# A change to a kernel

A Trainium2 kernel in raw Bass. Each change is traced through the code before it is run; then its result is given, and at the end why.

## The inputs

From the reference program:

~~~python
D_MODEL = 1024
BATCH = 1
SEQ = 256
DEPTH = 2
CHUNK = 128
N_SGU_GROUPS = 8
SGU_WIDTH = D_MODEL
SGU_GROUP = SGU_WIDTH // N_SGU_GROUPS
DIFF_HEAD_DIM = 64
N_DIFF_HEADS = D_MODEL // (2 * DIFF_HEAD_DIM)
DIFF_QK_WIDTH = N_DIFF_HEADS * 2 * DIFF_HEAD_DIM
DIFF_V_WIDTH = N_DIFF_HEADS * 2 * DIFF_HEAD_DIM
Q_BLOCK = 128
ROPE_THETA = 10000.0
N_BRANCH = 2
IN_WIDTH = 2 * SGU_WIDTH + 2 * DIFF_QK_WIDTH + DIFF_V_WIDTH + N_BRANCH * D_MODEL
SPLITS = [SGU_WIDTH, 2 * SGU_WIDTH, 2 * SGU_WIDTH + DIFF_QK_WIDTH,
          2 * SGU_WIDTH + 2 * DIFF_QK_WIDTH,
          2 * SGU_WIDTH + 2 * DIFF_QK_WIDTH + DIFF_V_WIDTH]
D_FF = 2816
ALPHA = (2.0 * DEPTH) ** 0.25
BETA = (8.0 * DEPTH) ** -0.25
LN_EPS = 1e-5
DEPTH_2 = 1
GRID_W = 64
CTX_LEN = 256
NA_HEADS = 8
NA_HEAD_DIM = 64
NA_WIN_ROWS = 8
NA_WIN_COLS = 16
GLA_HEADS = 4
GLA_DK = 64
GLA_DV = 128
GLA_GATE_RANK = 16
GLA_GATE_TAU = 16.0
GLA_LOG_ALPHA_MIN = -1.0
GLA_CHUNK = 64
N_MOD = 6
NORM_EPS = 1e-6
def setup_inputs(seed=0):
    out = dict(first_inputs(seed))
    for name, value in second_inputs(seed + 1).items():
        if name != "x":
            out[name + "_2"] = value
    return out
def setup_inputs(seed=0):
    import zlib
    import numpy as np
    out = dict(_drawn_inputs(seed))
    spreads = {}
    factors = {'gate_b': 8.0,
     'sgu_ln_g': 8.0,
     'sgu_ln_b': 8.0,
     'sgu_b': 8.0,
     'lam': 3.629,
     'diff_ln_g': 8.0,
     'b_mod_2': 2.829,
     'norm1_g_2': 5.413,
     'norm2_g_2': 3.695,
     'na_q_norm_g_2': 8.0,
     'na_k_norm_g_2': 8.0,
     'na_rpb_2': 8.0,
     'gla_norm_g_2': 8.0}
    for name, (base, spread) in spreads.items():
        noise = np.random.default_rng([zlib.crc32(name.encode()), seed]).standard_normal(out[name].shape)
        drawn = base * np.exp(spread * noise) if base else spread * noise
        out[name] = __import__('jax').numpy.asarray(drawn.astype(out[name].dtype))
    for name, factor in factors.items():
        out[name] = (out[name] * factor).astype(out[name].dtype)
    return out
~~~

## The kernel

This version passes the check below. Parts that the changes do not touch are left out, as marked.

~~~python
import math
from contextlib import ExitStack
import numpy as np
import concourse.bass as bass
from concourse import mybir
F32 = mybir.dt.float32
F32R = mybir.dt.float32r
ALU = mybir.AluOpType
ACTF = mybir.ActivationFunctionType
AX = mybir.AxisListType
D = 1024
T = 256
# ... lines 13 to 15 left out
LN_EPS = 1e-5
RMS_EPS = 1e-6
NEG = -1e30
MODS = ({10: (0, 0, 0), 12: (0, 0, 1)}, {10: (1, 3, 0), 12: (1, 3, 1)},
        {6: (2, 5, 0), 8: (2, 5, 1), 12: (2, 6, 0), 14: (2, 6, 1)}, {10: (3, 9, 0), 12: (3, 9, 1)})
# ... lines 21 to 29 stand in the diff
    c = np.zeros((128, C_ALL), np.float32)
    p = np.arange(128)
    c[:, C_ID:C_ID + 128] = np.eye(128)
    c[:, C_CM + 128:C_CM + 256] = np.where(p[None, :] <= p[:, None], 0.0, NEG)
    pos = np.arange(T, dtype=np.float32)
    inv = (np.float32(10000.0) ** (-np.arange(0, 64, 2, dtype=np.float32) / np.float32(64))).astype(np.float32)
# ... lines 36 to 42 stand in the diff
    c[:, C_COSG:C_COSG + T] = np.cos(ang)
    c[:, C_SING:C_SING + T] = np.sin(ang) * np.where(p % 32 < 16, -1.0, 1.0)[:, None]
    c[p ^ 16, C_PERMG + p] = 1.0
    c[:, C_SCAN:C_SCAN + 768] = 1.0
    c[:, [C_SCAN + i for i in (0, 64, 128, 192, 256, 512, 576, 640, 704)]] = 0.0
# ... lines 48 to 57 left out
class Signal:
    def __init__(self, sem):
        self.sem, self.n, self.value = sem, 0, {}
    def did(self, *names, by=1):
        self.n += by
        for name in names:
            self.value[name] = self.n
        return self.sem
# ... lines 66 to 71 left out
class Engine:
    def __init__(self, e):
        self.e, self.past, self.counting = e, {}, isinstance(e, Nobody)
    def wait_ge(self, signal, name):
        value = 1 if self.counting else signal.value[name]
        if self.past.get(signal, 0) < value:
            self.e.wait_ge(signal.sem, value)
            self.past[signal] = value
class Ring:
    def __init__(self, n):
        self.n, self.i, self.freed, self.slot, self.before = n, -1, [()] * n, {}, {}
    def use(self, name, *freed_by):
        self.i = (self.i + 1) % self.n
        self.slot[name], self.before[name] = self.i, self.freed[self.i]
        self.freed[self.i] = freed_by
# ... lines 87 to 233 left out
    at, held, turn = {}, set(), [4]
# ... lines 235 to 237 left out
        at[name] = turn[0] % 8
# ... lines 239 to 244 left out
        held.update(at[name] for name in names)
# ... lines 246 to 288 left out
def program(nc, I, out):
    ctx = ExitStack()
    def sb(stack, name, shape, dt=F32):
        return stack.enter_context(nc.sbuf_tensor(name, list(shape), dt))
    def shifted(stack, name, n):
        room = sb(stack, name, [128, n * T + 64], F32R)
        return lambda by: room[:, by:by + n * T].rearrange("p (k c) -> p k c", k=n)
    def some(stack, name, n, shape, dt=F32):
        return [sb(stack, f"{name}{i}", shape, dt) for i in range(n)]
    def signal(name):
        return Signal(ctx.enter_context(nc.semaphore(name)))
    with ctx:
# ... lines 301 to 305 left out
        CST, ROWS, TAB, GB, CXIN, C2IN, WAIN, NMIN, STORED = [signal("s_" + n) for n in (
            "cst", "rows", "tables", "gb", "ctx", "c2", "wa", "nm", "stored")]
        XIN = [signal(f"s_x{i}") for i in range(2)]
        FIRST = [signal(f"s_first{i}") for i in range(2)]
# ... lines 310 to 320 stand in the diff
        modc = sb(ctx, "modc", [128, 48, 2])
        raw = some(ctx, "raw", 3, [128, 2048])
        whi = some(ctx, "whi", 4, [128, 1024 + 64], F32R)
        wlo = some(ctx, "wlo", 4, [128, 1024 + 64], F32R)
# ... lines 325 to 327 left out
        sel = sb(ctx, "sel", [128, 4])
# ... lines 329 to 338 left out
        ident = cst[:, C_ID:C_ID + 128]
# ... lines 340 to 345 left out
        XTh, XTl, MXh, MXl = room_h(MOVES), room_l(MOVES), room_h(STANDS), room_l(STANDS)
        csa = sb(xst, "csa", [128, C_FIRST - C_SHARED])
        st6 = sb(xst, "st6", [128, 2, 2, 6])
        mv = sb(xst, "mv", [128, 2, 2])
# ... lines 350 to 356 stand in the diff
        with ExitStack() as st:
            ffn1 = ffn_bufs(st, "ffn1")
            sums1 = some(st, "sums1", 2, [128, 512])
        with ExitStack() as st:
            SG = sb(st, "SG", [128, 8, T])
            Q = sb(st, "Q", [128, 8, T])
# ... lines 363 to 369 stand in the diff
            OS = some(st, "OS", 2, [128, 2, 128])
            sv = some(st, "sv", 2, [128, 32])
        V = XTf[:, :, :].rearrange("p k t -> p (k t)").rearrange("p (t c) -> p t c", t=2)
        HAh, HAl, HBh, HBl = HCh[:, :, 0:T], HCl[:, :, 0:T], HCh[:, :, T:512], HCl[:, :, T:512]
# ... lines 374 to 379 left out
        ev = some(xst, "ev", 4, [128, T])
        with ExitStack() as st:
            ffn3 = ffn_bufs(st, "ffn3")
            sums3 = some(st, "sums3", 2, [128, 512])
        xst.close()
        st = ExitStack()
        c2 = sb(st, "c2", [128, C_IN - C_FIRST])
        rb = c2[:, 0:T]
        tmp = some(st, "tmp", 4, [128, T])
        QNT = sb(st, "QNT", [128, 4, T])
        KNT = sb(st, "KNT", [128, 4, 512])
        V2 = sb(st, "V2", [128, 4, 512])
# ... lines 392 to 425 left out
        st.close()
        FFN = [ffn1, ffn1, ffn1, ffn3, ffn4]
        SUMS = [sums1, sums1, sums1, sums3]
        def cc(a, n):
            return c2[:, a - C_FIRST:a - C_FIRST + n]
# ... lines 431 to 440 left out
        def lo_part(n):
            a, b, at = chunks[parts[n][0]][3][parts[n][1]][2:]
            return wlo[n % 4][:, at:at + a * b].rearrange("p (k c) -> p k c", k=a)
        def raw_whole(c):
# ... lines 445 to 459 stand in the diff
        evr = Ring(4)
        for j in (1, 0):
            for k in range(8):
                evr.use((j, k), (XLO, ("two", j, k)))
        ntr = Ring(3)
        for n in range(2):
            ntr.use(("qg", n), (P2, ("rotq", n)))
        for t in range(2):
            ntr.use(("q", t), (TURN, ("q", t)))
        for n in range(2):
            ntr.use(("kg", n), (P2, ("rotk", n)))
        for t in (2, 3):
            ntr.use(("k", t), (TURN, ("k", t)))
        for h in range(4):
            ntr.use(("at", h), (P2, ("at", h)))
        t2r = Ring(4)
        for n in range(2):
            t2r.use(("uq", n), (P2, ("rotq", n)))
        for n in range(2):
            t2r.use(("uk", n), (P2, ("rotk", n)))
        for h in range(4):
            t2r.use(("og", h), (XLO, ("og", h)))
# ... lines 482 to 489 left out
        def chunk_here(q, c, j=None):
            if c:
                q.wait_ge(RAW[c % 3], c)
            else:
                q.wait_ge(FIRST[j], j)
# ... lines 495 to 499 left out
        def part_free(q, n):
            if n >= 4:
                q.wait_ge(MM, ("w", n - 4))
        def ring_free(q, ring, name):
            for signal_, done in ring.before[name]:
                q.wait_ge(signal_, done)
        def first_block_gone(q):
            q.wait_ge(MM, ("vg", 3))
# ... lines 508 to 511 left out
        def linear_attention_gone(q):
# ... lines 513 to 515 left out
            q.wait_ge(SMALL, "o")
            q.wait_ge(A2, ("kn", 3))
        def sync(e):
            q = Engine(e)
            def load(c):
# ... lines 521 to 525 left out
                elif c >= 3:
                    q.wait_ge(MOD, ("whole", c - 3))
                src, nk, width, _ = chunks[c]
                dst = raw[c % 3][:, 0:nk * width].rearrange("p (k c) -> p k c", k=nk)
                e.dma_start(dst, src).then_inc(RAW[c % 3].did(c, by=16), 16)
            def load_first(j):
                src, nk, width, hs = chunks[0]
                dst = raw[0][:, 0:nk * width].rearrange("p (k c) -> p k c", k=nk)
                cs = hs[j][1]
                e.dma_start(dst[:, :, cs], src[:, :, cs]).then_inc(FIRST[j].did(j, by=16), 16)
            def load_bias(h):
                rpb = I["na_rpb_2"]
                for j in range(2):
                    src = bass.AP(rpb.tensor, rpb.offset + h * 465 + (5 - j) * 31 - 48, [[1, 64], [31, 6], [1, 64]])
                    e.dma_start(BT[64 * j:64 * j + 64, h, :, :], src).then_inc(BIAS[h].did(h, by=16), 16)
            def store(c):
                q.wait_ge(A2, ("out", c))
                e.dma_start(out[0, :, c * 256:(c + 1) * 256].rearrange("(t p) c -> p t c", p=128),
                            OUT[:, :, c * 256:(c + 1) * 256]).then_inc(STORED.did(c, by=16), 16)
            e.dma_start(cst[:, :], I["cst"][:, 0:C_SHARED]).then_inc(CST.did(0, by=16), 16)
            for t in range(2):
                e.dma_start(X[:, t, :], I["x"][0, t * 128:(t + 1) * 128, :]).then_inc(XIN[t].did(t, by=16), 16)
# ... lines 548 to 563 left out
            q.wait_ge(STORED, 3)
        def tensor(e):
            q, w = Engine(e), Weights(chunks, parts, whole, on_dve)
            emptied = {b: () for b in range(8)}
            def empty(b):
                for signal_, done in emptied[b]:
                    q.wait_ge(signal_, done)
            def gemm_a(o, X, *names, n=None, nk=8, k0=0, w0=0, nc_=128, first=True, last=True, back=True, ready=None, coming=None):
# ... lines 572 to 574 left out
                if coming:
# ... lines 576 to 586 left out
                    m.then_inc(MM.did(("w", n), *names), 1)
# ... lines 588 to 600 left out
                m.then_inc(MM.did(*names), 1)
            def gemm_b(name, nparts, nk, X, tiles, banks, width, ready=None, tail=4, between=None):
                def product(n, p, ti, t, names):
# ... lines 604 to 618 left out
                    if names:
                        m.then_inc(MM.did(*names), 1)
# ... lines 621 to 636 left out
                    if between and t != tiles[-1]:
                        between()
            def xt(k):
                return XTh[:, k, :], XTl[:, k, :]
            def xt_b(k, t):
# ... lines 642 to 647 stand in the diff
                    empty(b)
                    for j in range(4):
                        k = 4 * c + j
                        m = e.transpose(bank[b][:, j * 128:(j + 1) * 128], X[:, t, k * 128:(k + 1) * 128], ident)
                    m.then_inc(TURN.did(("x", s, t, c)), 1)
# ... lines 653 to 661 left out
            def modulation(g, i):
                b = 7
                q.wait_ge(DMD, ("sums", g))
                q.wait_ge(PST, "sel")
                empty(b)
                for j in range(4):
                    for m in range(2):
                        at = 2 * m if g < 4 else 0
# ... lines 670 to 675 stand in the diff
                if h == 0:
                    empty(3)
                    q.wait_ge(AMD, ("silu", 1))
                chunk_here(q, c)
# ... lines 680 to 682 left out
                m.then_inc(MOD.did(("whole", c), ("mod", g)), 1)
            def mod_columns(g, b, m):
                q.wait_ge(AMD, ("row", g))
                q.wait_ge(TAB, "cmb")
                for j in range(4):
                    mm = e.matmul(bank[b][:, 2 * j:2 * j + 2], spare[0:m, j * 128:(j + 1) * 128], cmb[0:m, :], start=True, stop=True)
                mm.then_inc(MOD.did(("columns", g)), 1)
# ... lines 690 to 729 left out
            def turn_rows():
                q.wait_ge(ROWS, "rows")
                e.transpose(bank[7][:, 0:128], rows, ident).then_inc(TURN.did("rows"), 1)
                emptied[7] = ((AMD, "cols"),)
            def mixer(l):
                s = 3 * l + 1
                calls = [0]
                def turn_ws():
# ... lines 738 to 740 left out
                    q.wait_ge(PMX, ("ws", l))
                    for b in range(2):
                        empty(b)
                        for j in range(4):
                            m = e.transpose(bank[b][:, j * 128:(j + 1) * 128], ws[:, 4 * b + j, :], ident)
                        m.then_inc(TURN.did(("ws", l, b)), 1)
                        emptied[b] = ((AMX, ("ws", l, b)),)
                ready = x_ready(s)
# ... lines 749 to 768 stand in the diff
                    q.wait_ge(AMX, ("ws", l, 1))
                    empty(b)
                    for g in (2 * g2, 2 * g2 + 1):
                        for t in range(2):
                            o = (g % 2) * 256 + t * 128
                            m = e.matmul(bank[b][:, o:o + 128], V[:, t, g * 128:(g + 1) * 128], wsT[:, g, :], start=True, stop=True)
                    m.then_inc(SMALL.did(("sgu", l, g2)), 1)
                    emptied[b] = ((DMX, ("sg", l, 2 * g2 + 1)),)
                for n in range(8):
                    b = n % 4
# ... lines 779 to 786 stand in the diff
                def scores(h):
                    q.wait_ge(PMX, ("rot", l, 8 + h))
                    for m in range(2):
                        b, r = 4 + m, slice(64 * m, 64 * m + 64)
                        empty(b)
                        e.matmul(bank[b][:, 0:256], Q[r, h, 128:256], K[r, h, :], start=True, stop=True)
                        e.matmul(bank[b][:, 256:384], Q[r, h, 0:128], K[r, h, 0:128], start=True, stop=True).then_inc(
                            SMALL.did(("s", l, h, m)), 1)
                        emptied[b] = ((DAT, ("max", l, h, m)),)
                def turn_p(h):
                    q.wait_ge(DAT, ("p", l, h))
                    empty(6)
                    for j in range(3):
                        m = e.transpose(bank[6][:, j * 128:(j + 1) * 128], P[h % 2][:, 0, j * 128:(j + 1) * 128], ident)
                    m.then_inc(TURN.did(("p", l, h)), 1)
                    emptied[6] = ((AAT, ("p", l, h)),)
                def values(h):
                    A_, hs = AT[h % 2], slice(h * 128, (h + 1) * 128)
                    q.wait_ge(AAT, ("p", l, h))
                    q.wait_ge(AMX, ("val", l, 1, 1))
# ... lines 807 to 812 left out
                def turn_o(h):
# ... lines 814 to 817 left out
                    m.then_inc(TURN.did(("o", l, h)), 1)
# ... lines 819 to 863 left out
            def modulated(j, k2, b):
# ... lines 865 to 869 left out
                m.then_inc(TURN.did(("two", j, k2)), 1)
                emptied[b] = ((D2, ("two", j, 2 * k2 + 1)),)
            def second():
# ... lines 873 to 879 left out
                def between():
# ... lines 881 to 888 left out
                    if calls[0] == 3:
                        for k2 in range(4):
# ... lines 891 to 896 left out
                            m.then_inc(TURN.did(("tf", k2)), 1)
# ... lines 898 to 1155 left out
                def finish(c):
# ... lines 1157 to 1163 left out
                    m.then_inc(TURN.did(("out", c)), 1)
# ... lines 1165 to 1182 left out
            q.wait_ge(DMX, "zero")
            warm(5)
            q.wait_ge(CST, 0)
            for t in range(2):
                q.wait_ge(XIN[t], t)
# ... lines 1188 to 1202 left out
        def scalar(e):
# ... lines 1204 to 1210 left out
            def turn_x(s, t):
                for c in range(2):
                    b = (0, 1, 2, 0)[2 * t + c]
                    q.wait_ge(TURN, ("x", s, t, c))
                    e.activation(XTh[:, 4 * c:4 * c + 4, t * 128:(t + 1) * 128], bank[b][:, :].rearrange("p (k c) -> p k c", k=4),
                                 ACTF.Copy).then_inc(XHI.did(("x", s, t, c)), 1)
            def mod_row(g):
                q.wait_ge(MOD, ("mod", g))
                q.wait_ge(MOD, ("columns", g - 1))
                e.activation(spare[0:2, :], bank[3][0:2, :], ACTF.Copy).then_inc(AMD.did(("row", g)), 1)
            def ffn_up(i, at):
                Hh, _, S, Hf = FFN[i]
                for f in range(0, NF, 2):
# ... lines 1224 to 1226 left out
                    for j in range(2):
# ... lines 1228 to 1230 left out
                        q.wait_ge(MM, ("up", i, k))
# ... lines 1232 to 1238 left out
            def turn_rows():
                q.wait_ge(TURN, "rows")
# ... lines 1241 to 1257 left out
            def mixer(l):
                calls = [0]
                def turn_ws():
                    calls[0] += 1
                    if calls[0] == 5:
                        for b in range(2):
                            q.wait_ge(TURN, ("ws", l, b))
                            e.activation(wsT[:, 4 * b:4 * b + 4, :], bank[b][:, :].rearrange("p (a b) -> p a b", a=4), ACTF.Copy).then_inc(
                                AMX.did(("ws", l, b)), 1)
                w.pass_b(8, 3, turn_ws)
                for t in range(2):
                    if t:
                        w.more(3)
# ... lines 1271 to 1281 stand in the diff
                for n in range(8):
                    w.pass_by(1)
                    q.wait_ge(MM, ("u", l, n))
                    ring_free(q, tm[l], ("g", n))
                    e.activation(mtmp[tm[l].slot["g", n]][:, :], bank[n % 4][:, 0:T], ACTF.Gelu).then_inc(AMX.did(("u", l, n)), 1)
                    if n:
                        high("ha", HAh, n - 1, mtmp[tm[l].slot["g", n - 1]], ("a", l, n - 1))
                high("ha", HAh, 7, mtmp[tm[l].slot["g", 7]], ("a", l, 7))
                w.pass_b(8, 2)
                for t in range(2):
                    if t:
                        w.more(3)
                    q.wait_ge(MM, ("val", l, t))
                    for c in range(2):
                        e.activation(VAL[:, t, c * 512:(c + 1) * 512], bank[4 + 2 * t + c][:, :], ACTF.Copy).then_inc(
                            AMX.did(("val", l, t, c)), 1)
                q.wait_ge(DMX, ("lam", l, 1))
                e.activation(lp[:, 2:4], lp[:, 0:2], ACTF.Exp).then_inc(AMX.did(("lam", l)), 1)
# ... lines 1300 to 1306 left out
                def turn_p(h):
                    q.wait_ge(TURN, ("p", l, h))
                    if h >= 2:
                        q.wait_ge(SMALL, ("o", l, h - 2))
                    e.activation(AT[h % 2][:, :], bank[6][:, 0:384], ACTF.Copy).then_inc(AAT.did(("p", l, h)), 1)
                def squares(h):
                    v = sv[h % 2]
                    q.wait_ge(SMALL, ("o", l, h))
                    if h >= 2:
                        q.wait_ge(TURN, ("o", l, h - 2))
# ... lines 1317 to 1319 left out
                def high_o(h):
                    q.wait_ge(TURN, ("o", l, h))
                    q.wait_ge(DMX, ("dg", l))
                    e.activation(HBh[:, h, :], bank[3][:, 256:512], ACTF.Copy, scale=lamv[:, 1:2]).then_inc(XHI.did(("hb", l, h)), 1)
# ... lines 1324 to 1333 left out
                for n in range(16):
                    w.pass_by(1)
                    q.wait_ge(MM, ("gate", l, n))
                    q.wait_ge(DMX, ("gbh", l))
                    q.wait_ge(DMX, ("sg", l, 7))
                    e.activation(G[:, n, :], bank[n % 3][:, 0:T], ACTF.Tanh, bias=gbh[:, n:n + 1], scale=0.5).then_inc(
# ... lines 1340 to 1358 left out
            def context():
                calls = [0]
                q.wait_ge(CXIN, 0)
# ... lines 1362 to 1368 left out
            def second():
# ... lines 1370 to 1374 left out
                def between():
# ... lines 1376 to 1379 left out
                    if calls[0] == 3:
                        for k2 in range(4):
                            q.wait_ge(TURN, ("tf", k2))
# ... lines 1383 to 1386 left out
                q.wait_ge(MM, ("vg", 0))
                first_block_gone(q)
                for ti, t in enumerate((2, 3, 0, 1)):
                    q.wait_ge(MM, ("vg", ti))
                    e.activation(VG[:, t, :], bank[ti][:, :], ACTF.Copy).then_inc(A2.did(("vg", ti)), 1)
                for n in range(2):
                    w.pass_by(1)
                    q.wait_ge(MM, ("qg", n))
# ... lines 1395 to 1407 left out
                def headturn(name, t, dst, scale):
# ... lines 1409 to 1413 left out
                    e.activation(o, bank[B2["turn" + name, t]][:, :].rearrange("p (j r c) -> p j r c", j=4, r=2), ACTF.Copy,
                                 scale=scale).then_inc(A2.did((name + "n", t)), 1)
# ... lines 1416 to 1600 left out
        def vector(e):
# ... lines 1602 to 1608 left out
            def sum_up(c):
# ... lines 1610 to 1612 left out
                if h == 0 and g:
                    q.wait_ge(MOD, ("columns", BEFORE[g]))
# ... lines 1615 to 1632 left out
            def mod_columns(g, b):
                q.wait_ge(MOD, ("columns", g))
                e.tensor_copy(modc[:, 4 * g:4 * g + 4, :], bank[b][:, 0:8].rearrange("p (a b) -> p a b", b=2)).then_inc(DMD.did(g), 1)
            def ffn_up(i, scale, at):
                Hh, Hl, S, Hf = FFN[i]
                for f in range(0, NF, 2):
# ... lines 1639 to 1641 left out
                    for j in range(2):
# ... lines 1643 to 1648 left out
                        e.scalar_tensor_tensor(Hf[s][:, :], S[s][:, :], scale, bank[b][:, T:2 * T], ALU.mult, ALU.mult).then_inc(
# ... lines 1650 to 1660 left out
            def layernorm(j, g, gbn, turn=True):
                for t in range(2):
                    q.wait_ge(MM, ("down", j // 3 * 2 + j % 3 // 2, t) if j % 3 != 1 else ("out", j // 3, t))
# ... lines 1664 to 1673 left out
                    q.wait_ge(GB, gbn)
# ... lines 1675 to 1686 left out
            def mixer(l):
                w.pass_b(8, 3)
                w.more(3)
                for t in range(2):
                    for c in range(2):
                        q.wait_ge(AMX, ("V", l, t, c))
                        e.bn_stats(st6[:, t, c, :], V[:, t, c * 512:(c + 1) * 512]).then_inc(DMX.did(("stats", l, t, c)), 1)
                    q.wait_ge(DMX, ("stats", l, t, 1))
                    e.bn_aggr(mv[:, t, :], st6[:, t, :, :].rearrange("p a b -> p (a b)")).then_inc(DMX.did(("aggr", l, t)), 1)
                    q.wait_ge(DMX, ("aggr", l, t))
                    e.tensor_scalar(rs[:, t, 0:1], mv[:, t, 1:2], LN_EPS, None, ALU.add).then_inc(DMX.did(("var", l, t)), 1)
                    q.wait_ge(GB, (1, 5)[l])
                    e.scalar_tensor_tensor(V[:, t, :], V[:, t, :], mv[:, t, 0:1], gb[:, 0, :], ALU.subtract, ALU.mult).then_inc(
                        DMX.did(("vg", l, t)), 1)
# ... lines 1701 to 1718 stand in the diff
                    q.wait_ge(SMALL, ("sgu", l, g // 2))
                    e.tensor_tensor(SG[:, g, :].rearrange("p (t c) -> p t c", t=2), o,
                                    bs[:, g, :].unsqueeze(1).broadcast_to([128, 2, 128]), ALU.add).then_inc(DMX.did(("sg", l, g)), 1)
                def low(name, dst, dh, n, src):
                    q.wait_ge(XHI, (name, l, n))
# ... lines 1724 to 1732 stand in the diff
                w.more(3)
                for j in range(2):
                    e.tensor_tensor_reduce(
                        lamt[:, 128 * j:128 * j + 64], lamt[:, 128 * j:128 * j + 64], lamt[:, 128 * j + 64:128 * j + 128],
                        1.0, 0.0, ALU.mult, ALU.add, lp[:, j:j + 1]).then_inc(DMX.did(("lam", l, j)), 1)
                q.wait_ge(AMX, ("lam", l))
                e.scalar_tensor_tensor(lamv[:, 0:1], lp[:, 3:4], -LAM_INIT[l], lp[:, 2:3], ALU.add, ALU.subtract).then_inc(DMX.did(("neglam", l)), 1)
                e.tensor_scalar(lamv[:, 1:2], col(R_DG + l), 1.0 - LAM_INIT[l], None, ALU.mult).then_inc(DMX.did(("dg", l)), 1)
                e.tensor_scalar(gbh[:, :], cols[:, R_GB + 16 * l:R_GB + 16 * l + 16], 0.5, None, ALU.mult).then_inc(DMX.did(("gbh", l)), 1)
                def maxima(h):
                    P_, v = P[h % 2], sv[h % 2]
                    if h >= 2:
                        q.wait_ge(TURN, ("p", l, h - 2))
                    for m in range(2):
                        b = 4 + m
                        q.wait_ge(SMALL, ("s", l, h, m))
                        e.tensor_tensor_reduce(P_[:, m, 0:256], bank[b][:, 0:256], cm, 1.0, -3e38, ALU.add, ALU.max,
                                               v[:, 2 * m:2 * m + 1]).then_inc(DAT.did(), 1)
                        e.tensor_tensor_reduce(P_[:, m, 256:384], bank[b][:, 256:384], cm[:, 128:256], 1.0, -3e38, ALU.add, ALU.max,
# ... lines 1752 to 1754 left out
                def weigh(h):
# ... lines 1756 to 1759 left out
                    q.wait_ge(DMX, ("neglam", l))
# ... lines 1761 to 1792 left out
                for n in range(8):
                    w.pass_by(1)
                    q.wait_ge(MM, ("b0", l, n))
                    q.wait_ge(PMX, ("gate", l, n))
                    e.tensor_tensor(SG[:, n, :], bank[(16 + n) % 3][:, 0:T], G[:, n, :], ALU.mult).then_inc(DMX.did(("b0", l, n)), 1)
                    if 16 + n < len(ATT):
                        attention(16 + n)
                for n in range(8):
                    w.pass_by(1)
                    q.wait_ge(MM, ("b1", l, n))
                    q.wait_ge(PMX, ("gate", l, 8 + n))
                    ring_free(q, tm[l], ("m", n))
                    e.tensor_tensor(mtmp[tm[l].slot["m", n]][:, :], bank[(24 + n) % 3][:, 0:T], G[:, 8 + n, :], ALU.mult).then_inc(
# ... lines 1806 to 1810 left out
            def unit_rows(j, src, t, at):
# ... lines 1812 to 1814 left out
                if j == 0:
                    q.wait_ge(TURN, ("two", 1, 3))
# ... lines 1817 to 1823 left out
            def modulated(j, k2, b):
                q.wait_ge(TURN, ("two", j, k2))
# ... lines 1826 to 1850 left out
            def second():
# ... lines 1852 to 1949 left out
                        e.tensor_tensor(s[:, :].rearrange("p (t c) -> p t c", t=2), bank[B2["at", h]][:, :].rearrange("p (t c) -> p t c", t=2),
                                        gm.unsqueeze(1).broadcast_to([128, 2, 256]), ALU.mult).then_inc(D2.did(("at", h)), 1)
# ... lines 1952 to 2055 left out
                for n in range(8):
                    w.pass_by(1)
                    q.wait_ge(MM, ("wo", n))
                    e.scalar_tensor_tensor(XTf[:, n, :], bank[(32 + n) % 3][:, 0:T], sh[:, 16 + n, 0:1], XTf[:, n, :], ALU.mult,
                                           ALU.add).then_inc(D2.did(("wo", n)), 1)
                q.wait_ge(SMALL, ("sq", 7))
# ... lines 2062 to 2085 left out
                for c in range(4):
                    for k0 in (0, 8, 16):
                        for j in range(2):
                            w.pass_by(1)
                            if k0 == 16:
                                m = 2 * c + j
                                q.wait_ge(MM, ("down2", m))
# ... lines 2093 to 2095 left out
            e.memset(XTf[:, 0:2, :], 0.0).then_inc(DMX.did("zero"), 1)
# ... lines 2097 to 2109 left out
        def gpsimd(e):
# ... lines 2111 to 2117 left out
            def load_gb(n, g, b):
                e.dma_start(gb[:, 0, :], bass.AP(g.tensor, g.offset, [[0, 128], [1, D]])).then_inc(GB.did(by=16), 16)
                e.dma_start(gb[:, 1, :], bass.AP(b.tensor, b.offset, [[0, 128], [1, D]])).then_inc(GB.did(n, by=16), 16)
            def load_rows():
                def row(at, n, src):
                    e.dma_start(rows[at:at + n, :], src.rearrange("(n c) -> n c", c=128)).then_inc(ROWS.did(by=16), 16)
                e.memset(rows, 0.0).then_inc(PST.did("rows"), 1)
                q.wait_ge(PST, "rows")
                e.dma_start(rows[0:32, :], I["gate_b"].rearrange("l b (n c) -> (l b n) c", c=128)).then_inc(ROWS.did(by=16), 16)
                e.dma_start(rows[R_DG:R_DG + 2, :], I["diff_ln_g"]).then_inc(ROWS.did(by=16), 16)
# ... lines 2128 to 2132 left out
                e.dma_start(rows[R_BA:R_BA + 4, :], I["gla_b_alpha_2"][0].rearrange("d (n c) -> (d n) c", c=128)).then_inc(ROWS.did(by=16), 16)
                e.dma_start(rows[R_GN:R_GN + 1, :], I["gla_norm_g_2"]).then_inc(ROWS.did(by=16), 16)
                for j in range(2):
                    e.dma_start(rows[R_NQ:R_NQ + 1, j * 64:j * 64 + 64], I["na_q_norm_g_2"]).then_inc(ROWS.did(by=16), 16)
                    e.dma_start(rows[R_NK:R_NK + 1, j * 64:j * 64 + 64], I["na_k_norm_g_2"]).then_inc(ROWS.did("rows", by=16), 16)
# ... lines 2138 to 2147 left out
            def mixer(l):
                q.wait_ge(DLN, ("y", 3 * l, 1, 1))
                e.dma_start(ws, I["sgu_w"][l].rearrange("g t r -> t g r")).then_inc(MIN[l].did(by=16), 16)
                bsrc, lsrc = I["sgu_b"][l], I["lam"][l]
                e.dma_start(bs, bass.AP(bsrc.tensor, bsrc.offset, [[0, 128], [128, 8], [1, 128]])).then_inc(MIN[l].did(by=16), 16)
                e.dma_start(lamt, bass.AP(lsrc.tensor, lsrc.offset, [[0, 128], [1, 256]])).then_inc(MIN[l].did("in", by=16), 16)
                q.wait_ge(MIN[l], "in")
                e.affine_select(out=ws, in_=ws, compare_op=ALU.is_ge, fill=0.0, base=0, pattern=[[0, 8], [-1, 128]],
                                channel_multiplier=1).then_inc(PMX.did(("ws", l)), 1)
                w.pass_b(8, 3)
                w.more(3)
                for t in range(2):
                    q.wait_ge(DMX, ("var", l, t))
                    e.tensor_tensor(rs[:, t, 1:2], rs[:, t, 0:1], nhalf, ALU.pow).then_inc(PMX.did(("rs", l, t)), 1)
                q.wait_ge(DMX, ("v", l, 1))
# ... lines 2163 to 2182 stand in the diff
                    for kind, h in ATT[slot]:
                        if kind == "N":
                            v = sv[h % 2]
                            q.wait_ge(DAT, ("ms", l, h))
                            e.tensor_tensor(v[:, 24:26], v[:, 22:24], half[:, 0:2], ALU.pow).then_inc(PAT.did(("rs", l, h)), 1)
                for n in range(16):
                    w.pass_by(1)
                    q.wait_ge(AMX, ("gate", l, n))
                    e.tensor_scalar(G[:, n, :], G[:, n, :], 0.5, 0.5, ALU.mult, ALU.add).then_inc(PMX.did(("gate", l, n)), 1)
# ... lines 2192 to 2196 left out
                for n in range(8):
                    w.pass_by(1)
                    s = mtmp[tm[l].slot["m", n]]
                    q.wait_ge(DMX, ("b1", l, n))
                    e.tensor_tensor(s[:, :], s[:, :], SG[:, n, :], ALU.add).then_inc(PMX.did(("m", l, n)), 1)
# ... lines 2202 to 2205 left out
            def second():
# ... lines 2207 to 2211 left out
                e.dma_start(c2[:, :], I["cst"][:, C_FIRST:C_IN]).then_inc(C2IN.did("c2", by=16), 16)
# ... lines 2213 to 2215 left out
                for d in range(2):
                    e.dma_start(SO[16 * d:16 * d + 16, 2 + d, :], I["gla_w_alpha_2"][0, d]).then_inc(WAIN.did("wa", by=16), 16)
                e.dma_start(nm[:, :, :], I["cst"][:, C_IN:C_CMB].rearrange("p (a c) -> p a c", a=2)[:, :, 0:64]).then_inc(NMIN.did("nm", by=16), 16)
                def rotate(name, n, dst):
                    q.wait_ge(D2, ("perm" + name + "c", n))
                    e.tensor_tensor(dst, dst, tmp[t2r.slot["u" + name, n]][:, :], ALU.add).then_inc(P2.did(("rot" + name, n)), 1)
# ... lines 2222 to 2248 left out
                def bias(h):
                    q.wait_ge(NMIN, "nm")
                    q.wait_ge(BIAS[h], h)
# ... lines 2252 to 2260 left out
                    e.tensor_tensor(ATG[:, h, :, :], s4[:, :, 0, :], s4[:, :, 1, :], ALU.add).then_inc(P2.did(("at", h)), 1)
# ... lines 2262 to 2289 left out
            e.memset(sel[:, :], 0.0).then_inc(PST.did("sel0"), 1)
            q.wait_ge(PST, "sel0")
            e.memset(sel[:, 0:1], 1.0).then_inc(PST.did(), 1)
            e.memset(sel[:, 3:4], 1.0).then_inc(PST.did("sel"), 1)
            e.dma_start(csa[:, :], I["cst"][:, C_SHARED:C_FIRST]).then_inc(TAB.did(by=16), 16)
# ... lines 2295 to 2353 left out
~~~

## The check

Each version is built for the chip and then run in the instruction-level simulator with its race detector on. The run must end, and the outputs must be finite and agree with the reference within bounds. A version can fail by a data race, a semaphore race, a deadlock, NaN or inf, wrong values, a read of memory that it has not written, or a refusal by the build. The simulator fills memory that was never written with NaN and refuses most reads of bytes that still belong to an earlier tile. The race detector takes semaphore waits and drains, with what follows from them, as order. Queue order serves between TensorE's matmuls and transposes, except in the row-tile case below; on another engine it does not order a compute instruction's write after an earlier compute instruction's read, whatever the distance. It also counts as data races, when nothing orders them, two engines on one PSUM bank and 32-partition quadrant, reads included; two matmuls from different row tiles of one tiling mode into one bank and quadrant; and two Pool instructions in which different Q7 cores both read or both write the same 16 partitions, the cores being counted from each operand's start partition. A wait on an engine's compute instruction covers its earlier compute instructions. Most reads of SBUF or PSUM bytes last written under another tensor's name are refused, padding included.

## Change 1, to the kernel above

~~~diff
--- before.py
+++ after.py
@@ -21,9 +21,9 @@
 BEFORE = {3: 0, 5: 3, 6: 5, 9: 6}
 LAM_INIT = [0.8 - 0.6 * math.exp(-0.3 * n) for n in range(2)]
 C_ID, C_SHARED, C_CM = 0, 128, 128
-C_COS, C_SIN, C_PERM, C_FIRST = 384, 640, 896, 1024
+C_COS, C_SIN, C_FIRST = 384, 640, 896
 C_COSG, C_SING, C_PERMG, C_SCAN, C_GM, C_IN, C_NEG, C_CMB, C_ALL = (
-    1024, 1280, 1536, 1664, 2432, 2688, 2944, 3200, 3202)
+    896, 1152, 1408, 1536, 2304, 2560, 2816, 3072, 3074)
 R_GB, R_DG, R_C, R_CC, R_N1, R_N2, R_BM, R_BA, R_GN, R_NQ, R_NK, R_ALL = (
     0, 32, 34, 42, 50, 58, 66, 114, 118, 119, 120, 121)
 def constants():
@@ -36,7 +36,6 @@
     ang = (pos[None, :] * inv[(p % 32)][:, None]).astype(np.float32)
     c[:, C_COS:C_COS + T] = np.cos(ang)
     c[:, C_SIN:C_SIN + T] = np.sin(ang) * np.where(p % 64 < 32, -1.0, 1.0)[:, None]
-    c[p ^ 32, C_PERM + p] = 1.0
     fr = (np.float32(10000.0) ** (-np.arange(16, dtype=np.float32) / np.float32(16))).astype(np.float32)
     where = np.where((p % 64 < 32)[:, None], (np.arange(T) // 64)[None, :], (np.arange(T) % 64)[None, :]).astype(np.float32)
     ang = (where * fr[p % 16][:, None]).astype(np.float32)
@@ -310,11 +309,12 @@
         RAW = [signal(f"s_raw{i}") for i in range(3)]
         MIN = [signal(f"s_mixer{i}") for i in range(2)]
         BIAS = [signal(f"s_bias{h}") for h in range(8)]
+        ROT = [signal(f"s_rotary{i}") for i in range(4)]
         MM, TURN, SMALL, MOD = [signal("s_pe_" + n) for n in ("gemm", "turn", "small", "mod")]
         WHI, XHI, AFF, AMX, AAT, AMD, A2 = [signal("s_act_" + n) for n in ("w", "x", "ffn", "mix", "att", "mod", "two")]
         WLO, XLO, DFF, DLN, DMX, DAT, DMD, D2 = [signal("s_dve_" + n) for n in ("w", "x", "ffn", "ln", "mix", "att", "mod", "two")]
         WLP, PST, PLN, PMX, PAT, P2 = [signal("s_pool_" + n) for n in ("w", "start", "ln", "mix", "att", "two")]
-        signals = [CST, ROWS, TAB, GB, CXIN, C2IN, WAIN, NMIN, STORED, *XIN, *FIRST, *RAW, *MIN, *BIAS, MM, TURN, SMALL, MOD,
+        signals = [CST, ROWS, TAB, GB, CXIN, C2IN, WAIN, NMIN, STORED, *XIN, *FIRST, *RAW, *MIN, *BIAS, *ROT, MM, TURN, SMALL, MOD,
                    WHI, XHI, AFF, AMX, AAT, AMD, A2, WLO, XLO, DFF, DLN, DMX, DAT, DMD, D2, WLP, PST, PLN, PMX, PAT, P2]
         bank = [ctx.enter_context(nc.psum_tensor(f"bank{i}", [128, 512], F32)) for i in range(8)]
         cst = sb(ctx, "cst", [128, C_SHARED])
@@ -350,7 +350,7 @@
         rs = sb(xst, "rs", [128, 2, 4])
         gbh = sb(xst, "gbh", [128, 16])
         sb(xst, "gap1", [128, 68])
-        cm, cos, sin, perm = csa[:, 0:256], csa[:, 256:512], csa[:, 512:768], csa[:, 768:896]
+        cm, cos, sin = csa[:, 0:256], csa[:, 256:512], csa[:, 512:768]
         def ffn_bufs(st, name, at=STANDS):
             return (shifted(st, name + "Hh", NF)(at), shifted(st, name + "Hl", NF)(at),
                     some(st, name + "S", 2, [128, T]), some(st, name + "Hf", 2, [128, T]))
@@ -363,7 +363,7 @@
             K = sb(st, "K", [128, 8, T])
             VAL = sb(st, "VAL", [128, 2, D])
             G = sb(st, "G", [128, 16, T])
-            mtmp = some(st, "mtmp", 4, [128, T])
+            mtmp = some(st, "mtmp", 6, [128, T])
             sm = sb(st, "sm", [128, 16])
             P = some(st, "P", 2, [128, 2, 384])
             AT = some(st, "AT", 2, [128, 384])
@@ -445,15 +445,12 @@
             return raw[c % 3][:, 0:2048].rearrange("p (k c) -> p k c", k=4)
         tm = []
         for l in range(2):
-            r = Ring(4)
+            r = Ring(6)
             for n in range(16):
-                r.use(("s", n), (SMALL, ("perm", l, n)), (DMX, ("cos", l, n)))
-                if n:
-                    r.use(("u", n - 1), (PMX, ("rot", l, n - 1)))
+                r.use(("s", n), (ROT[n % 4], ("turned", l, n)), (DMX, ("cos", l, n)))
+                r.use(("u", n), (PMX, ("rot", l, n)))
             for n in range(8):
                 r.use(("g", n), (XLO, ("ha", l, n)))
-                if n == 0:
-                    r.use(("u", 15), (PMX, ("rot", l, 15)))
             for n in range(8):
                 r.use(("m", n), (XLO, ("m", l, n)))
             tm.append(r)
@@ -642,6 +639,9 @@
                 return XTh[:, k, t * 128:(t + 1) * 128], XTl[:, k, t * 128:(t + 1) * 128]
             def mx_b(k, t):
                 return MXh[:, k, t * 128:(t + 1) * 128], MXl[:, k, t * 128:(t + 1) * 128]
+            def settle(b):
+                empty(b)
+                e.transpose(bank[b][:, 256:384], ident, ident)
             def turn_x(s, t):
                 for c in range(2):
                     b = (0, 1, 2, 0)[2 * t + c]
@@ -670,6 +670,7 @@
                         mm = e.matmul(bank[b][:, 2 * j:2 * j + 2], SUMS[i][m][:, j * 128:(j + 1) * 128], sel[:, at:at + 2],
                                       start=m == 0, stop=m == 1)
                 mm.then_inc(MOD.did(("columns", g)), 1)
+                settle(b)
                 emptied[b] = ((DMD, g),)
             def modulation_whole(g, h):
                 c = w.take_whole()
@@ -749,20 +750,12 @@
                 gemm_b(("V", l), 8, 1, xt_b, (0, 1), [[4, 5], [6, 7]], 1024, lambda k, t: ready(k, ts=(t,)), tail=3, between=turn_ws)
                 for b in range(4, 8):
                     emptied[b] = ((AMX, ("V", l, (b - 4) // 2, b % 2)),)
-                def rotate(n):
-                    b = 4 + n % 2
-                    q.wait_ge(AMX, ("qk", l, n))
-                    empty(b)
-                    e.matmul(bank[b][:, 0:T], perm, mtmp[tm[l].slot["s", n]][:, :], start=True, stop=True).then_inc(
-                        SMALL.did(("perm", l, n)), 1)
-                    emptied[b] = ((DMX, ("sin", l, n)),)
+                settle(3)
                 for n in range(16):
                     b = n % 4
                     empty(b)
                     gemm_a(bank[b][:, 0:T], xt, ("qk", l, n))
                     emptied[b] = ((AMX, ("qk", l, n)),)
-                    if n:
-                        rotate(n - 1)
                 for g2 in range(4):
                     b = 6 + g2 % 2
                     q.wait_ge(DMX, ("v", l, 1))
@@ -779,8 +772,6 @@
                     empty(b)
                     gemm_a(bank[b][:, 0:T], xt, ("u", l, n))
                     emptied[b] = ((AMX, ("u", l, n)),)
-                    if n == 0:
-                        rotate(15)
                 gemm_b(("val", l), 8, 1, xt_b, (0, 1), [[4, 5], [6, 7]], 1024, tail=2)
                 for b in range(4, 8):
                     emptied[b] = ((AMX, ("val", l, (b - 4) // 2, b % 2)),)
@@ -1271,11 +1262,18 @@
                     q.wait_ge(MM, ("V", l, t))
                     for c in range(2):
                         e.activation(V[:, t, c * 512:(c + 1) * 512], bank[4 + 2 * t + c][:, :], ACTF.Gelu).then_inc(AMX.did(("V", l, t, c)), 1)
+                def turned(n):
+                    ring_free(q, tm[l], ("u", n))
+                    q.wait_ge(AMX, ("qk", l, n))
+                    for p in range(0, 128, 32):
+                        e.dma_start(mtmp[tm[l].slot["u", n]][p:p + 32, :], mtmp[tm[l].slot["s", n]][p ^ 32:(p ^ 32) + 32, :]).then_inc(
+                            ROT[n % 4].did(("turned", l, n), by=16), 16)
                 for n in range(16):
                     w.pass_by(1)
                     q.wait_ge(MM, ("qk", l, n))
                     ring_free(q, tm[l], ("s", n))
                     e.activation(mtmp[tm[l].slot["s", n]][:, :], bank[n % 4][:, 0:T], ACTF.Copy).then_inc(AMX.did(("qk", l, n)), 1)
+                    turned(n)
                 def high(name, dst, n, src, made):
                     q.wait_ge(PMX, made)
                     e.activation(dst[:, n, :], src[:, :], ACTF.Copy).then_inc(XHI.did((name, l, n)), 1)
@@ -1701,18 +1699,22 @@
                     q.wait_ge(PMX, ("rs", l, t))
                     q.wait_ge(DMX, ("vg", l, t))
                     e.scalar_tensor_tensor(V[:, t, :], V[:, t, :], rs[:, t, 1:2], gb[:, 1, :], ALU.mult, ALU.add).then_inc(DMX.did(("v", l, t)), 1)
-                def rotate(n):
-                    b, dst, j, scale = 4 + n % 2, (Q, K)[n // 8], n % 8, (0.125, 1.0)[n // 8]
-                    u = mtmp[tm[l].slot["u", n]]
-                    q.wait_ge(SMALL, ("perm", l, n))
-                    ring_free(q, tm[l], ("u", n))
-                    e.scalar_tensor_tensor(u[:, :], bank[b][:, 0:T], scale, sin, ALU.mult, ALU.mult).then_inc(DMX.did(("sin", l, n)), 1)
+                def times_cos(n):
+                    dst, j, scale = (Q, K)[n // 8], n % 8, (0.125, 1.0)[n // 8]
+                    q.wait_ge(AMX, ("qk", l, n))
                     e.scalar_tensor_tensor(dst[:, j, :], mtmp[tm[l].slot["s", n]][:, :], scale, cos, ALU.mult, ALU.mult).then_inc(
                         DMX.did(("cos", l, n)), 1)
+                def times_sin(n):
+                    u, scale = mtmp[tm[l].slot["u", n]], (0.125, 1.0)[n // 8]
+                    q.wait_ge(ROT[n % 4], ("turned", l, n))
+                    e.scalar_tensor_tensor(u[:, :], u[:, :], scale, sin, ALU.mult, ALU.mult).then_inc(DMX.did(("sin", l, n)), 1)
                 for n in range(16):
                     w.pass_by(1)
                     if n:
-                        rotate(n - 1)
+                        times_cos(n - 1)
+                    if n > 1:
+                        times_sin(n - 2)
+                times_cos(15)
                 q.wait_ge(MIN[l], "in")
                 for g in range(8):
                     o = bank[6 + g // 2 % 2][:, (g % 2) * 256:(g % 2) * 256 + 256].rearrange("p (t c) -> p t c", t=2)
@@ -1724,9 +1726,9 @@
                     e.tensor_tensor(dst[:, n, :], src[:, :], dh[:, n, :].bitcast(F32), ALU.subtract).then_inc(XLO.did((name, l, n)), 1)
                 for n in range(8):
                     w.pass_by(1)
-                    if n == 0:
-                        rotate(15)
-                    else:
+                    if n < 2:
+                        times_sin(14 + n)
+                    if n:
                         low("ha", HAl, HAh, n - 1, mtmp[tm[l].slot["g", n - 1]])
                 low("ha", HAl, HAh, 7, mtmp[tm[l].slot["g", 7]])
                 w.pass_b(8, 2)
@@ -2163,20 +2165,21 @@
                 load_gb((2, 6)[l], I["ln_g"][l, 1], I["ln_b"][l, 1])
                 def rotate(n):
                     dst, j = (Q, K)[n // 8], n % 8
+                    q.wait_ge(DMX, ("sin", l, n))
                     q.wait_ge(DMX, ("cos", l, n))
                     e.tensor_tensor(dst[:, j, :], dst[:, j, :], mtmp[tm[l].slot["u", n]][:, :], ALU.add).then_inc(PMX.did(("rot", l, n)), 1)
                 for n in range(16):
                     w.pass_by(1)
-                    if n:
-                        rotate(n - 1)
+                    if n > 1:
+                        rotate(n - 2)
                 for n in range(8):
                     w.pass_by(1)
                     s = mtmp[tm[l].slot["g", n]]
                     q.wait_ge(AMX, ("u", l, n))
                     q.wait_ge(DMX, ("sg", l, n))
                     e.tensor_tensor(s[:, :], s[:, :], SG[:, n, :], ALU.mult).then_inc(PMX.did(("a", l, n)), 1)
-                    if n == 0:
-                        rotate(15)
+                    if n < 2:
+                        rotate(14 + n)
                 w.pass_b(8, 2)
                 w.more(3)
                 def attention(slot):
~~~

### Trace

1. Hunks in order.
- Constants: `C_PERM` and its fill go; `C_FIRST` 1024→896, later offsets drop by 128; `csa` is 768 wide, `perm` goes.
- New DMA signals `ROT[0..3]`, added to `signals`.
- `mtmp` 4→6 tiles; ring `tm[l]` has 6 slots, order s0,u0,s1,u1,…, then g, then m.
- TensorE: new `settle(b)`, a transpose into `bank[b][:, 256:384]`; called in `modulation` (bank 7) and in `mixer` (bank 3); `rotate` (banks 4/5, `SMALL ("perm")`) goes.
- ScalarE: `turned(n)`, four SBUF→SBUF DMAs from slot s to slot u on `ROT[n % 4]`.
- VectorE: `rotate` splits into `times_cos`, `times_sin`; tail `times_sin(14)`, `times_sin(15)`.
- GpSimd: `rotate` also waits on `("sin")`, lags by two; tail 14, 15.

2. Constants. Gaps are kept: 896→1152→1408→1536→2304→2560→2816→3072→3074 gives 256, 256, 128, 768, 256, 256, 256, 2, as before. `csa` = 896−128 = 768 columns; `sin = csa[:, 512:768]` ends at the edge. `cc` and the `c2` load are relative to `C_FIRST`. Consistent.

3. Values. The old matmul with `c[p ^ 32, C_PERM + p] = 1` gave out[p] = s[p^32]. The DMA writes u[p:p+32] from s[p^32:(p^32)+32] for p = 0, 32, 64, 96, sources 32, 0, 96, 64. Same permutation, all 128 partitions of u written under the same `mtmp` name before `times_sin` reads it. Scale and `sin` are unchanged. All operands are fp32 SBUF, so no cast is asked of the ACT queue.

4. Ring slots. s_n is use 2n, u_n use 2n+1, modulo 6: s takes slots 0,2,4 and u takes 1,3,5. s_n follows s_{n−3}: waits `ROT ("turned", n−3)` and `DMX ("cos", n−3)`, its two readers. u_n follows u_{n−3}: waits `PMX ("rot", n−3)`, which itself follows `("sin", n−3)`. Middle trip n=7: s slot 14%6=2 after s4, u slot 3 after u4. Last: s15 slot 0, u15 slot 1. g0..g7 are uses 32..39, slots 2,3,4,5,0,1,2,3: after s13, u13, s14, u14, s15, u15, g0, g1. ScalarE calls `ring_free(q, tm[l], ("g", n))` for each. Every reuse has its wait.

5. `ROT` counting. Each n adds 64; `did` leaves the name at the total after the fourth DMA. ROT[0]: n=0→64, 4→128, 8→192, 12→256. Can n+4's increments fill a wait for n? The Trainium skill, "DMA: Bandwidth & Descriptors", warns that two DMAs in flight on one semaphore allow this. `turned(n+4)` is issued after ScalarE's `ring_free(("s", n+3))`, which waits on ROT for `("turned", n)` in full. For n=12 no successor exists in the layer; layer 1's n=0 comes after `ring_free(("g", 4))` and earlier waits on the same engine (s15 waits turned 12). VectorE's wait for turned(n): `turned(n+4)` waits `("rot", n+1)`, after `("sin", n+1)`, after `times_sin(n)` whose wait has passed. Closed on both waiters.

6. Same-engine order on ScalarE. `turned` has `q.wait_ge(AMX, ("qk", l, n))` before the DMA reads s. Closed by that line. On VectorE, `times_sin` runs in place after its ROT wait; `times_cos(n)` waits `AMX ("qk", n)`.

7. Progress in the qk loop. ScalarE trip n needs turned(n−3), cos(n−3), rot(n−3). VectorE issues cos(k) at trip k+1 and sin(k) at trip k+2; GpSimd issues rot(k) at trip k+2. So rot(n−3) sits at trip n−1 on both. The bodies of `w.pass_by` are left out; the printed `ring_free` waits all point to earlier trips.

8. Progress in the tail. VectorE: cos15, sg0..7, then sin14 (trip 0), sin15, low0 (trip 1). GpSimd: rot13 in the qk loop, a0, rot14, a1, rot15. ScalarE: g1 needs rot13, g3 needs rot14, g5 needs rot15, `high(0)` needs a0. rot14 needs sin14, which needs turned14 only. a1 needs `AMX ("u", 1)`, issued at ScalarE trip 1 before `high(0)`. sin15 precedes low0. No cycle. `scores(h)` waits `("rot", 8+h)`; PMX counts in order, so this covers rot h.

9. Waits lost with the TensorE `rotate`: `AMX ("qk", n)`, `empty(4/5)`, and `emptied[4/5] = DMX sin`. Banks 4/5 now keep `emptied = AMX ("V", …)` until the val gemm; the Gelu reads precede `("qk", 0)` on ScalarE, and `empty(b)` in the qk loop waits on those at n=4, so they are covered. The qk banks are still guarded by `empty(b)` with `AMX ("qk", n−4)`. The sgu banks 6/7 are untouched.

10. `settle(3)`. It calls `empty(3)` and writes `bank[3][:, 256:384]`, after all V matmuls. The V gemm uses banks 4–7, `turn_ws` 0–1, `turn_x` 0,1,2. The next access to bank 3 is the qk matmul n=3, in TensorE queue order, and ScalarE's copy waits on `MM ("qk", 3)`, which covers the earlier transpose. Whether `emptied[3]` holds the last reader of bank 3 is decided in lines left out; the n=3 `empty(3)` relies on the same entry.

11. `settle(b)` in `modulation`, b = 7. The order is:
`mm.then_inc(MOD.did(("columns", g)), 1)`, then `settle(b)`, then `emptied[b] = ((DMD, g),)`.
The increment fires when the last matmul completes. `settle` calls `empty(7)`, but `emptied[7]` still holds the previous entry, already waited on by the `empty(b)` at the top; `wait_ge` skips it through `past`. So the transpose into `bank[7][:, 256:384]` follows with no wait and carries no increment.

12. The reader. VectorE `mod_columns(g, b)`: `q.wait_ge(MOD, ("columns", g))`, then `tensor_copy(modc[...], bank[b][:, 0:8]...)`. That wait covers the last matmul and earlier ones, not the transpose issued after it. In the other direction TensorE does not wait on `DMD g` before the transpose, since that entry is set one line later. Do disjoint columns (0:8 against 256:384) help? The Trainium skill, "PSUM — Partial Sum Buffer", states that two engines on one bank and quadrant collide even at different addresses. The copy reads all 128 partitions; the transpose of `ident` writes all 128. All four quadrants of bank 7 overlap, unordered. The call passing b to `mod_columns` is left out, but `emptied[b] = ((DMD, g),)` names this copy as bank 7's reader. The missing edge holds on every schedule and for each g taken through `modulation` (3, 5, 6, 9 by `MODS`).

13. Flags and space. The transpose comes after every column group has closed, so written-bits do not disturb sums; the next groups use `start=m == 0`. Space: `mtmp` grows 2 KiB per partition, `csa` shrinks 512 B; the total cannot be formed from the printed lines. A full transpose of fp32 `ident` into fp32 PSUM matches the legal form of an SBUF-in, PSUM-out transpose.

14. Weighing. The rotary rewrite closes on slots, semaphores, values and progress. The certain fault is the unordered TensorE write to bank 7 against VectorE's read of the same bank and quadrants, first at g=3 (`MODS[0]`, entry 12), before the first mixer. A space refusal is possible but unshown. The forecast is a data race of the PSUM bank-conflict kind.

Verdict before the run: it fails with a data race (chance of passing: 7 in 100).

### Result

The version failed with a data race.

~~~text
PsumBankConflict: PSUM bank conflict (core 0): DVE READ(bank7) and the earlier PE WRITE(bank7) both use PSUM bank 7, partitions 0-31, and nothing orders them: the earlier instruction is PE instruction #803 and engine DVE is only synchronized with PE instructions through #802.
Prior Instruction I-8957 :  PE Matmult out=[dt.float32@bank7_set+256:[[512, 128], [1, 128]]] in=[dt.float32@cst_set:[[128, 128], [1, 128]], dt.float32@cst_set:[[128, 128], [1, 128]]] start_tensor_calc=True stop_tensor_calc=True is_transpose=True tile_size=(128, 128) tile_position=(0, 0) 
Current Instruction I-3910 : DVE TensorCopy wait:S[s_pe_mod]>=1 out=[dt.float32@modc_set:[[96, 128], [1, 8]]] in=[dt.float32@bank7_set:[[512, 128], [1, 8]]]  update:S[s_dve_mod]++1
~~~

## Trying a fix

Steps 11 and 12 found this fault. PE #803 is the `settle(b)` transpose into bank 7; the `s_pe_mod` wait of VectorE's `modc` copy reaches only #802, the last column matmul. The `("columns", g)` increment has to move onto the transpose, which keeps `settle` last.

~~~diff
--- before.py
+++ after.py
@@ -642,5 +642,5 @@
             def settle(b):
                 empty(b)
-                e.transpose(bank[b][:, 256:384], ident, ident)
+                return e.transpose(bank[b][:, 256:384], ident, ident)
             def turn_x(s, t):
                 for c in range(2):
@@ -670,6 +670,5 @@
                         mm = e.matmul(bank[b][:, 2 * j:2 * j + 2], SUMS[i][m][:, j * 128:(j + 1) * 128], sel[:, at:at + 2],
                                       start=m == 0, stop=m == 1)
-                mm.then_inc(MOD.did(("columns", g)), 1)
-                settle(b)
+                settle(b).then_inc(MOD.did(("columns", g)), 1)
                 emptied[b] = ((DMD, g),)
             def modulation_whole(g, h):
~~~

The wait on `("columns", g)` now covers the transpose and, with it, the earlier matmuls, so the copy from bank 7 follows both. The count of `MOD` is unchanged, and `emptied[7]` still names the copy for the next writer. The transpose clears written-bits but no data in columns 0 to 8. `settle(3)` has its reader's wait through `("qk", 3)`, but its `emptied[3]` rests on left-out lines. A later fault in the rotary part could still show; passing is likely. Chance of passing: 82 in 100.

The patched version passed the check.

The run confirms that moving the `("columns", g)` increment onto the transpose removes the conflict, in the simulator only, since the patched version was not run on a chip. The patch cures the fault. The rotary rewrite stays. The forecast's doubt about `emptied[3]` rests on left-out lines, as it says; no run tested `settle(3)` alone.

## Why change 1 failed

The rule is the check's own: a wait on an engine's compute instruction covers its earlier compute instructions, never a later one. Before the change, the matmul that carries the increment was the last write to bank 7 ahead of the copy, so the copy's wait covered every write.

A run on a chip would go wrong whenever the two overlap: the Trainium skill, "PSUM — Partial Sum Buffer", reports status 1004 and mostly wrong data for colliding reads, here landing in `modc` (not run).

The trace in hindsight. Steps 11 and 12 decided it, with the right pair of instructions. Two steps misread `MODS`. Step 12 lists the groups as "3, 5, 6, 9"; the middle fields are 0, 3, 5, 6, 9. Step 14 says "first at g=3 (`MODS[0]`, entry 12)"; that entry is `(0, 0, 1)`, and the message shows g=0, with `modc` at offset 0 and `s_pe_mod` at 1. Steps 7, 10 and 12 rested on left-out lines: `w.pass_by`, `emptied[3]` and the bank passed to `mod_columns`. The message confirms bank 7. The patched version keeps the rotary rewrite and six `mtmp` tiles, so its pass answers the doubts on space, progress and bank 3 for the simulator.

To carry over. When a TensorE instruction is added after the matmul that carries a PSUM bank's completion increment, check whether it writes the same bank and quadrant that the waiting engine reads or writes. Disjoint columns do not separate them, so either that engine's wait must cover the added write, or the added write must wait for that engine's access.
